# Separate statistics tile for the final block's normalization in the expert phase's tail

A Trainium2 kernel in raw Bass, reviewed for correctness before it was run.

## The reference

~~~python
import math
import jax, jax.numpy as jnp
from jax import lax
import numpy as np
D_MODEL = 1024
BATCH = 1
SEQ = 2048
DEPTH = 1
HEAD_DIM = 64
DIFF_HEADS = 4
DIFF_V_DIM = 2 * HEAD_DIM
SWA_Q_HEADS = 8
SWA_KV_HEADS = 2
SWA_GROUP = SWA_Q_HEADS // SWA_KV_HEADS
WINDOW = 128
Q_BLOCK = 128
ROPE_THETA = 10000.0
N_GROUPS = 4
EXPERTS_PER_GROUP = 8
N_EXPERTS = N_GROUPS * EXPERTS_PER_GROUP
TOP_K_IN_GROUP = 2
EXPERT_FF = 512
EXPERT_BLOCK = 256
EPS = 1e-6
NEG = -1e30
DIFF_QK_COLS = DIFF_HEADS * 2 * HEAD_DIM
DIFF_V_COLS = DIFF_HEADS * DIFF_V_DIM
SWA_Q_COLS = SWA_Q_HEADS * HEAD_DIM
SWA_KV_COLS = SWA_KV_HEADS * HEAD_DIM
IN_COLS = 2 * DIFF_QK_COLS + DIFF_V_COLS + SWA_Q_COLS + 2 * SWA_KV_COLS
MIX_WIDTH = DIFF_V_COLS + SWA_Q_COLS
SPLITS = [DIFF_QK_COLS, 2 * DIFF_QK_COLS, 2 * DIFF_QK_COLS + DIFF_V_COLS,
          2 * DIFF_QK_COLS + DIFF_V_COLS + SWA_Q_COLS,
          2 * DIFF_QK_COLS + DIFF_V_COLS + SWA_Q_COLS + SWA_KV_COLS]
kernel_name = "hymba_diffattn_swasink_hiermoe"
def rms_norm(x, g):
    xf = x.astype(jnp.float32)
    y = xf * lax.rsqrt(jnp.mean(xf * xf, axis=-1, keepdims=True) + EPS)
    return (y * g.astype(jnp.float32)).astype(x.dtype)
def rope_tables(seq):
    inv = 1.0 / (ROPE_THETA ** (jnp.arange(0, HEAD_DIM, 2, dtype=jnp.float32) / HEAD_DIM))
    ang = jnp.arange(seq, dtype=jnp.float32)[:, None] * inv[None, :]
    return jnp.cos(ang), jnp.sin(ang)
def apply_rope(x, cos, sin):
    half = x.shape[-1] // 2
    shape = (1, x.shape[1]) + (1,) * (x.ndim - 3) + (half,)
    c = cos.reshape(shape).astype(x.dtype)
    s = sin.reshape(shape).astype(x.dtype)
    x1, x2 = x[..., :half], x[..., half:]
    return jnp.concatenate([x1 * c - x2 * s, x1 * s + x2 * c], axis=-1)
def diff_attention(q, k, v, lam, subln_g, lambda_init):
    B, S = q.shape[0], q.shape[1]
    nq = S // Q_BLOCK
    scale = HEAD_DIM ** -0.5
    qb = q.reshape(B, nq, Q_BLOCK, DIFF_HEADS, 2, HEAD_DIM).transpose(1, 0, 2, 3, 4, 5)
    kpos = jnp.arange(S)
    def block(args):
        qblk, i = args
        s = jnp.einsum('bqhcd,bkhcd->bhcqk', qblk, k).astype(jnp.float32) * scale
        qpos = i * Q_BLOCK + jnp.arange(Q_BLOCK)
        causal = kpos[None, :] <= qpos[:, None]
        p = jax.nn.softmax(jnp.where(causal, s, NEG), axis=-1)
        a = p[:, :, 0] - lam * p[:, :, 1]
        return jnp.einsum('bhqk,bkhd->bqhd', a.astype(v.dtype), v)
    o = lax.map(block, (qb, jnp.arange(nq)))
    o = o.transpose(1, 0, 2, 3, 4).reshape(B, S, DIFF_HEADS, DIFF_V_DIM)
    o = rms_norm(o, subln_g) * (1.0 - lambda_init)
    return o.reshape(B, S, DIFF_V_COLS)
def swa_sink_attention(q, k, v, sinks):
    B, S = q.shape[0], q.shape[1]
    nb = S // WINDOW
    scale = HEAD_DIM ** -0.5
    qb = q.reshape(B, nb, WINDOW, SWA_KV_HEADS, SWA_GROUP, HEAD_DIM)
    def with_prev(t):
        t = t.reshape(B, nb, WINDOW, SWA_KV_HEADS, HEAD_DIM)
        prev = jnp.concatenate([jnp.zeros_like(t[:, :1]), t[:, :-1]], axis=1)
        return jnp.concatenate([prev, t], axis=2)
    kw, vw = with_prev(k), with_prev(v)
    s = jnp.einsum('bnqkgd,bnjkd->bnkgqj', qb, kw).astype(jnp.float32) * scale
    qi = jnp.arange(WINDOW)[:, None]
    kj = jnp.arange(2 * WINDOW)[None, :]
    rel = qi + WINDOW - kj
    band = (rel >= 0) & (rel < WINDOW)
    blk = jnp.arange(nb)[:, None, None]
    valid = band[None] & ((blk * WINDOW + kj[None] - WINDOW) >= 0)
    s = jnp.where(valid[None, :, None, None], s, NEG)
    sink = jnp.broadcast_to(
        sinks.astype(jnp.float32).reshape(SWA_KV_HEADS, SWA_GROUP)[None, None, :, :, None, None],
        s.shape[:-1] + (1,))
    p = jax.nn.softmax(jnp.concatenate([s, sink], axis=-1), axis=-1)[..., :-1]
    o = jnp.einsum('bnkgqj,bnjkd->bnqkgd', p.astype(v.dtype), vw)
    return o.reshape(B, S, SWA_Q_COLS)
def hier_moe(xn, w_rg, b_rg, w_re, b_re, w_gate, w_up, w_down):
    B, S, D = xn.shape
    T = B * S
    xt = xn.reshape(T, D)
    pg = jax.nn.softmax((xt @ w_rg).astype(jnp.float32) + b_rg.astype(jnp.float32), axis=-1)
    p_top, g_idx = lax.top_k(pg, 1)
    el = ((xt @ w_re).astype(jnp.float32) + b_re.astype(jnp.float32)).reshape(T, N_GROUPS, EXPERTS_PER_GROUP)
    el_sel = jnp.take_along_axis(el, g_idx[:, :, None], axis=1)[:, 0]
    v2, i2 = lax.top_k(el_sel, TOP_K_IN_GROUP)
    gates = jax.nn.softmax(v2, axis=-1) * p_top
    expert_id = (g_idx * EXPERTS_PER_GROUP + i2).astype(jnp.int32)
    A = T * TOP_K_IN_GROUP
    NB = -(-A // EXPERT_BLOCK) + N_EXPERTS
    P = NB * EXPERT_BLOCK
    e_flat = expert_id.reshape(A)
    g_flat = gates.reshape(A)
    tok_flat = jnp.arange(A, dtype=jnp.int32) // TOP_K_IN_GROUP
    order = jnp.argsort(e_flat)
    e_s, g_s, tok_s = e_flat[order], g_flat[order], tok_flat[order]
    counts = jnp.bincount(e_flat, length=N_EXPERTS).astype(jnp.int32)
    start = jnp.cumsum(counts) - counts
    padded = ((counts + EXPERT_BLOCK - 1) // EXPERT_BLOCK) * EXPERT_BLOCK
    pad_end = jnp.cumsum(padded)
    pad_start = pad_end - padded
    dest = pad_start[e_s] + (jnp.arange(A, dtype=jnp.int32) - start[e_s])
    slot_tok = jnp.full((P,), T, jnp.int32).at[dest].set(tok_s)
    slot_gate = jnp.zeros((P,), jnp.float32).at[dest].set(g_s)
    block_start = jnp.arange(NB, dtype=jnp.int32) * EXPERT_BLOCK
    block_expert = jnp.minimum(jnp.searchsorted(pad_end, block_start, side='right'),
                               N_EXPERTS - 1).astype(jnp.int32)
    x_pad = jnp.concatenate([xt, jnp.zeros((1, D), xt.dtype)], axis=0)
    xs = x_pad[slot_tok].reshape(NB, EXPERT_BLOCK, D)
    def run_block(args):
        xb, e = args
        h = jax.nn.silu(xb @ w_gate[e]) * (xb @ w_up[e])
        return h @ w_down[e]
    ys = lax.map(run_block, (xs, block_expert)).reshape(P, D)
    out = jnp.zeros((T + 1, D), jnp.float32).at[slot_tok].add(ys.astype(jnp.float32) * slot_gate[:, None])[:T]
    return out.reshape(B, S, D).astype(xn.dtype)
def setup_inputs(seed: int = 0) -> dict:
    key = jax.random.key(seed)
    ks = jax.random.split(key, 20)
    f32 = jnp.float32
    L, D = DEPTH, D_MODEL
    nrm = lambda k, shape, s: jax.random.normal(k, shape, f32) * s
    return {
        "x": nrm(ks[0], (BATCH, SEQ, D), 1.0),
        "norm1_g": 1.0 + nrm(ks[1], (L, D), 0.05),
        "w_in": nrm(ks[2], (L, D, IN_COLS), D ** -0.5),
        "lambda_q1": nrm(ks[3], (L, HEAD_DIM), 0.1),
        "lambda_k1": nrm(ks[4], (L, HEAD_DIM), 0.1),
        "lambda_q2": nrm(ks[5], (L, HEAD_DIM), 0.1),
        "lambda_k2": nrm(ks[6], (L, HEAD_DIM), 0.1),
        "subln_g": 1.0 + nrm(ks[7], (L, DIFF_V_DIM), 0.05),
        "sinks": nrm(ks[8], (L, SWA_Q_HEADS), 0.5),
        "w_out": nrm(ks[9], (L, MIX_WIDTH, D), MIX_WIDTH ** -0.5),
        "norm2_g": 1.0 + nrm(ks[10], (L, D), 0.05),
        "w_router_group": nrm(ks[11], (L, D, N_GROUPS), D ** -0.5),
        "b_router_group": nrm(ks[12], (L, N_GROUPS), 0.01),
        "w_router_expert": nrm(ks[13], (L, D, N_EXPERTS), D ** -0.5),
        "b_router_expert": nrm(ks[14], (L, N_EXPERTS), 0.01),
        "w_gate": nrm(ks[15], (L, N_EXPERTS, D, EXPERT_FF), D ** -0.5),
        "w_up": nrm(ks[16], (L, N_EXPERTS, D, EXPERT_FF), D ** -0.5),
        "w_down": nrm(ks[17], (L, N_EXPERTS, EXPERT_FF, D), EXPERT_FF ** -0.5),
        "final_g": 1.0 + nrm(ks[18], (D,), 0.05),
    }
def reference(x, norm1_g, w_in, lambda_q1, lambda_k1, lambda_q2, lambda_k2, subln_g, sinks,
              w_out, norm2_g, w_router_group, b_router_group, w_router_expert, b_router_expert,
              w_gate, w_up, w_down, final_g):
    B, S, D = x.shape
    cos, sin = rope_tables(S)
    for l in range(DEPTH):
        lambda_init = 0.8 - 0.6 * math.exp(-0.3 * l)
        n1 = rms_norm(x, norm1_g[l])
        qkv = n1 @ w_in[l]
        dq, dk, dv, sq, sk, sv = jnp.split(qkv, SPLITS, axis=-1)
        dq = apply_rope(dq.reshape(B, S, DIFF_HEADS, 2, HEAD_DIM), cos, sin)
        dk = apply_rope(dk.reshape(B, S, DIFF_HEADS, 2, HEAD_DIM), cos, sin)
        dv = dv.reshape(B, S, DIFF_HEADS, DIFF_V_DIM)
        lam = (jnp.exp(jnp.sum(lambda_q1[l].astype(jnp.float32) * lambda_k1[l].astype(jnp.float32)))
               - jnp.exp(jnp.sum(lambda_q2[l].astype(jnp.float32) * lambda_k2[l].astype(jnp.float32)))
               + lambda_init)
        o_diff = diff_attention(dq, dk, dv, lam, subln_g[l], lambda_init)
        sq = apply_rope(sq.reshape(B, S, SWA_Q_HEADS, HEAD_DIM), cos, sin)
        sk = apply_rope(sk.reshape(B, S, SWA_KV_HEADS, HEAD_DIM), cos, sin)
        sv = sv.reshape(B, S, SWA_KV_HEADS, HEAD_DIM)
        o_swa = swa_sink_attention(sq, sk, sv, sinks[l])
        x = x + jnp.concatenate([o_diff, o_swa], axis=-1) @ w_out[l]
        n2 = rms_norm(x, norm2_g[l])
        x = x + hier_moe(n2, w_router_group[l], b_router_group[l], w_router_expert[l],
                         b_router_expert[l], w_gate[l], w_up[l], w_down[l])
    return rms_norm(x, final_g)
_drawn_inputs = setup_inputs
def setup_inputs(seed=0):
    import zlib
    import numpy as np
    out = dict(_drawn_inputs(seed))
    spreads = {}
    factors = {'lambda_q2': 200.0,
     'sinks': 25.583,
     'b_router_group': 3.837,
     'b_router_expert': 3.902,
     'lambda_q1': 2.896}
    for name, (base, spread) in spreads.items():
        noise = np.random.default_rng([zlib.crc32(name.encode()), seed]).standard_normal(out[name].shape)
        drawn = base * np.exp(spread * noise) if base else spread * noise
        out[name] = __import__('jax').numpy.asarray(drawn.astype(out[name].dtype))
    for name, factor in factors.items():
        out[name] = (out[name] * factor).astype(out[name].dtype)
    return out
~~~

## The kernel before

This version passed the check below.

Parts that the change does not touch are left out, as marked.

~~~python
import math
from contextlib import ExitStack
import numpy as np
import concourse.bass as bass
from concourse import mybir
F32 = mybir.dt.float32
F32R = mybir.dt.float32r
BF16 = mybir.dt.bfloat16
I32 = mybir.dt.int32
ALU = mybir.AluOpType
ACT = mybir.ActivationFunctionType
AX = mybir.AxisListType
P = 128
D = 1024
KD = D // P
SEQ = 2048
TILES = SEQ // P
HD = 64
DIFF_HEADS = 4
SWA_HEADS = 8
KV_HEADS = 2
IN_COLS = 2304
ROPE_HEADS = 26
QK_BLOCKS = ROPE_HEADS // 2
V_COLS = 640
EPS = 1e-6
NEG = -1e30
# ... lines 28 to 46 left out
def projection(nc, sem, x, xT, norm1_g, w_in, rope, ident_d, ident, power, passed, qk_d, v_d):
    with ExitStack() as ctx:
        def sb(name, shape, dt=F32):
            return ctx.enter_context(nc.sbuf_tensor(name, shape, dt))
        def ps(name, shape):
            return ctx.enter_context(nc.psum_tensor(name, shape, F32))
# ... lines 53 to 79 left out
        RAWS = len(raw)
        PIECE = P
        W_PIECES = IN_COLS // PIECE
# ... lines 83 to 106 left out
        GROUPS = [(0, 512, 0, 8, 0, 0), (512, 512, 8, 8, 2, 1), (1024, 512, None, 0, 0, 2),
                  (1536, 512, 16, 8, 0, 3), (2048, 256, 24, 2, 2, 1)]
        BATCH = [(0, 4), (4, 4), (8, 4), (12, 1)]
        with nc.Block() as block:
# ... lines 111 to 223 left out
            def _(dve):
# ... lines 225 to 238 left out
                def tile(t, s):
# ... lines 240 to 242 left out
                    LOWS = ((4, 7), (7, 11), (11, 16), (16, W_PIECES), (W_PIECES, W_PIECES))
# ... lines 244 to 279 left out
            def _(pool):
# ... lines 281 to 307 left out
                pool.memset(power[:, 0:1], -0.5).then_inc(power_ready, 1)
                pool.memset(power[:, 1:2], EPS).then_inc(power_ready, 1)
                pool.wait_ge(power_ready, 2)
                pool.wait_ge(gain_in, 16)
# ... lines 312 to 355 left out
WO_PARTS = 4
WO_SPLITS = KD * WO_PARTS
def attention(nc, sem, qk_d, v_d, lambdas, sinks, ident, passed, masks_d, o_d, mix_d, acc_d, n2_d, slots_d, empty_d,
              w_out, wo_hi, wo_lo, wo_raw, wo_split):
    LAG = 6
    RING = 7
    BUFS = 3
    KEEP = 2
    TURNED = 3
    CHUNK = 512
    DV = 2 * HD
    CHUNKS = SEQ // CHUNK
    PAIRS_SWA = SWA_HEADS // 2
    Q0, K0, V0 = 2 * DIFF_HEADS, 2 * DIFF_HEADS + PAIRS_SWA, DIFF_HEADS * DV
    DIFF_ORDER = [(h, i) for h in range(DIFF_HEADS - 1) for i in range(TILES)]
    DIFF_ORDER += [(DIFF_HEADS - 1, i) for i in range(2, TILES)] + [(DIFF_HEADS - 1, i) for i in range(2)]
    WORK = sum(i + 1 for _, i in DIFF_ORDER)
# ... lines 373 to 379 left out
    STEPS = []
# ... lines 381 to 388 left out
    N = len(STEPS)
    ROWS = len(ORDER)
    DIFF = [n for n in range(N) if STEPS[n][0] == "diff"]
    NEEDS = {min(n for n in DIFF if STEPS[n][1] == h and STEPS[n][2] * P // CHUNK >= c): (h, c)
             for h in range(DIFF_HEADS) for c in range(CHUNKS)}
    FIRST = {m: min(n for n in range(N) if STEPS[n][5] == m) for m in range(ROWS)}
    LAST = {m: max(n for n in range(N) if STEPS[n][5] == m) for m in range(ROWS)}
    ENDS = {n: m for m, n in LAST.items()}
    STATS = [7 if ORDER[m][0] == "window" else 6 if LAST[m] > FIRST[m] else 1 for m in range(ROWS)]
    STAT_END = [sum(STATS[:m + 1]) for m in range(ROWS)]
    LONG = [m for m in range(ROWS) if LAST[m] > FIRST[m]]
    OPENS = [ORDER[m][0] == "window" or ORDER[m][2] % 2 == 0 for m in range(ROWS)]
    OUTPUT = [sum(OPENS[:m + 1]) - 1 for m in range(ROWS)]
    CLOSES = {LAST[m]: m for m in range(ROWS) if ORDER[m][0] == "window" or ORDER[m][2] % 2 == 1}
    PLACE = [sum(OPENS[k] and ORDER[k][0] == ORDER[m][0] for k in range(m + 1)) - 1 for m in range(ROWS)]
    assert len(CLOSES) == OUTPUT[-1] + 1 and all(n % 2 == 1 for n in CLOSES)
    POOLED = set()
    COMBINED = [sum(n in DIFF and n not in POOLED for n in range(u + 1)) for u in range(N)]
    HALVED = [sum(n in POOLED for n in range(u + 1)) for u in range(N)]
    SLOTS = N + LAG + 4
    LAMBDA_INIT = 0.8 - 0.6 * math.exp(-0.3 * 0)
    LAMBDA_AT = 3
    assert RING > LAG > LAMBDA_AT + 1
    with ExitStack() as ctx:
        def sb(name, shape, dt=F32):
            return ctx.enter_context(nc.sbuf_tensor(name, shape, dt))
        def ps(name, shape):
            return ctx.enter_context(nc.psum_tensor(name, shape, F32))
# ... lines 417 to 457 left out
        LOAD = 5 * 16
        swa_in = [sem("p2_swa_in0"), sem("p2_swa_in1")]
        SWA_LOAD = 7 * 16
# ... lines 461 to 482 left out
        with nc.Block() as block:
# ... lines 484 to 547 left out
            def _(act):
# ... lines 549 to 555 left out
                def exp(n, c):
                    w = STEPS[n][4]
                    act.activation(prob[:, n % RING, c, 0:w], score[:, n % BUFS, c, 0:w], ACT.Exp,
                                   bias=nmax[:, c, n:n + 1], accum_out=part[:, c, n:n + 1]).then_inc(score_free, 1)
                for n in range(SLOTS):
                    if ENDS.get(n - 1) in LONG:
# ... lines 562 to 598 left out
            def _(pool):
# ... lines 600 to 608 left out
                for u in range(N):
# ... lines 610 to 613 left out
                    if kind == "window":
                        pool.tensor_tensor(slot, slot, scale[:, :, u:u + 1].to_broadcast([P, 2, w]), ALU.mult).then_inc(scaled, 1)
                        if 1 <= t <= KD:
                            split_w((t - 1) * WO_PARTS + u - FIRST[m])
                        continue
                    ins = pool.tensor_scalar(slot[:, 1, :], slot[:, 1, :], scale[:, 1, u:u + 1], lam[:, 5:6], ALU.mult, ALU.mult)
                    if u not in POOLED:
                        ins.then_inc(scaled, 1)
                        continue
                    pool.tensor_scalar(slot[:, 0, :], slot[:, 0, :], scale[:, 0, u:u + 1], None, ALU.mult).then_inc(halved, 1)
                    pool.wait_ge(halved, HALVED[u])
                    pool.tensor_tensor(slot[:, 0, :], slot[:, 0, :], slot[:, 1, :], ALU.add).then_inc(scaled, 1)
            @block.vector
            def _(dve):
                dve.wait_ge(const_in, 16)
                dve.tensor_copy(masks[:, :, :], masks_f).then_inc(mask_ready, 1)
                def lambda_sums():
# ... lines 631 to 634 left out
                    dve.wait_ge(sink_in, 16)
                    dve.tensor_scalar(nsink[:, :], sink[:, :], -1.0, None, ALU.mult).then_inc(sink_ready, 1)
                    dve.wait_ge(lam_step, 1)
                    dve.tensor_reduce(lam[:, 0:2], lam_prod[:, :, :], AX.X, ALU.add).then_inc(lam_step, 1)
                def lambda_difference():
                    dve.wait_ge(lam_step, 3)
# ... lines 641 to 646 left out
                def row_maximum(m):
                    a, b, end = FIRST[m], LAST[m] + 1, STAT_END[m]
                    dve.wait_ge(max_ready, b)
                    if ORDER[m][0] == "window":
# ... lines 651 to 653 left out
                        dve.tensor_tensor(below[:, 0, :, :], nrow_swa[:, :, :], nmax[:, :, a:b], ALU.subtract)\
                            .then_inc(stat_step, 1)
                        dve.tensor_tensor(below[:, 1, :, :], nrow_swa[:, :, :], by_pair(sink), ALU.add).then_inc(stat_step, 1)
                    else:
                        dve.tensor_reduce(nrow[:, :, m:m + 1], nmax[:, :, a:b], AX.X, ALU.min).then_inc(stat_step, 1)
# ... lines 659 to 661 left out
                def row_scale(m):
# ... lines 663 to 666 left out
                    if m not in LONG:
                        dve.reciprocal(scale[:, :, a:b], part[:, :, a:b]).then_inc(stat_step, 1)
                        return
                    if ORDER[m][0] == "window":
                        dve.tensor_tensor(under[:, :, a:b], part[:, :, a:b], exps[:, 0, :, :], ALU.mult).then_inc(stat_step, 1)
                        dve.wait_ge(stat_step, end - 3)
                        dve.tensor_tensor(total_swa[:, :, :], under[:, :, a:b], exps[:, 1, :, :], ALU.add).then_inc(stat_step, 1)
                        dve.wait_ge(stat_step, end - 2)
                        dve.reciprocal(inv_swa[:, :, :], total_swa[:, :, :]).then_inc(stat_step, 1)
                        dve.wait_ge(stat_step, end - 1)
                        dve.tensor_tensor(scale[:, :, a:b], exps[:, 0, :, :], inv_swa[:, :, :], ALU.mult).then_inc(stat_step, 1)
                        return
                    dve.tensor_tensor(under[:, :, a:b], part[:, :, a:b], fac[:, :, a:b], ALU.mult).then_inc(stat_step, 1)
                    dve.wait_ge(stat_step, end - 3)
                    dve.tensor_reduce(total[:, :, m:m + 1], under[:, :, a:b], AX.X, ALU.add).then_inc(stat_step, 1)
                    dve.wait_ge(stat_step, end - 2)
                    dve.reciprocal(inv[:, :, m:m + 1], total[:, :, m:m + 1]).then_inc(stat_step, 1)
                    dve.wait_ge(stat_step, end - 1)
                    dve.tensor_tensor(scale[:, :, a:b], fac[:, :, a:b], inv[:, :, m:m + 1].to_broadcast([P, 2, b - a]),
                                      ALU.mult).then_inc(stat_step, 1)
                for n in range(SLOTS):
                    if n == LAMBDA_AT:
# ... lines 689 to 694 left out
                    if 0 <= u < N and u in DIFF and u not in POOLED:
                        w = STEPS[u][4]
                        dve.wait_ge(scaled, u + 1)
                        dve.scalar_tensor_tensor(out=prob[:, u % RING, 0, 0:w], in0=prob[:, u % RING, 0, 0:w],
                                                 scalar=scale[:, 0, u:u + 1], in1=prob[:, u % RING, 1, 0:w],
                                                 op0=ALU.mult, op1=ALU.add).then_inc(a_ready, 1)
                    if n < N:
                        w = STEPS[n][4]
# ... lines 703 to 708 left out
            def _(pe):
# ... lines 710 to 713 left out
                def scores(n):
# ... lines 715 to 744 left out
                    mm.then_inc(score_ready, 1)
                def blocks(u):
                    w = STEPS[u][4]
                    return [(c, b) for c in range(2 if STEPS[u][0] == "window" else 1) for b in range(w // P)]
# ... lines 749 to 786 left out
N_GROUPS = 4
N_EXPERTS = 32
PER_GROUP = N_EXPERTS // N_GROUPS
LOGITS = N_GROUPS + N_EXPERTS
SLOT_BLOCKS = SEQ // P
LISTED = N_EXPERTS * SLOT_BLOCKS
def output_projection(nc, sem, x, o_d, mix_d, wo_hi, wo_lo, wo_raw, wo_split, subln_g, norm2_g, w_rg, b_rg, w_re, b_re,
                      ident, power, tables_d, n2_d, acc_d, slots_d, starts, ends, w_d, wg, wu,
                      hi_ready, lo_ready, next_raw, raw_in):
    LAMBDA_INIT = 0.8 - 0.6 * math.exp(-0.3 * 0)
    DV = 2 * HD
    DK = DIFF_HEADS
    G, E = N_GROUPS, N_EXPERTS
    PAD = 8
    TOPK = 2
    EARLY = 8
    LAST = TILES - 1
    with ExitStack() as ctx:
        def sb(name, shape, dt=F32):
            return ctx.enter_context(nc.sbuf_tensor(name, shape, dt))
        def ps(name, shape):
            return ctx.enter_context(nc.psum_tensor(name, shape, F32))
# ... lines 809 to 908 left out
        CONSTS = 16 * 5
        CHOOSE = 12
        PLACE = 12
        PLACED = TILES * PLACE
        with nc.Block() as block:
            @block.vector
            def _(dve):
# ... lines 916 to 920 left out
                def normalize(t, s):
                    dve.wait_ge(rstd_ready, t + 1)
                    if t >= 2:
                        dve.wait_ge(n2_turned, t - 1)
                        dve.wait_ge(stored[s], 16 * (t // 2))
                    dve.scalar_tensor_tensor(out=n2[:, s, :], in0=h[:, s, :], scalar=rstd[:, s:s + 1], in1=g_bc[:, :],
                                             op0=ALU.mult, op1=ALU.mult).then_inc(n2_ready, 1)
                def sub_norm(t, s):
                    dve.wait_ge(orstd_ready, t + 1)
# ... lines 930 to 949 left out
                def choose(t, s):
# ... lines 951 to 953 left out
                    if t >= 2:
                        dve.wait_ge(gate_exp, 2 * t - 2)
                    dve.tensor_tensor(lg[:, s, 0:G], lg_ps[t][:, 0:G], br_sb[:, 0:G], ALU.add).then_inc(choose_step, 1)
                    dve.tensor_tensor(lg[:, s, PAD:], lg_ps[t][:, G:], br_sb[:, G:], ALU.add).then_inc(lg_taken, 1)
                    dve.wait_ge(choose_step, base + 1)
                    dve.tensor_reduce(ngmax[:, s:s + 1], lg[:, s, 0:G], AX.X, ALU.max, negate=True)\
# ... lines 960 to 969 left out
                    dve.wait_ge(lg_taken, t + 1)
                    dve.tensor_tensor(el[:, :], lg[:, s, PAD:], other[:, :], ALU.add).then_inc(choose_step, 1)
                    dve.wait_ge(choose_step, base + 7)
                    dve.max(top[:, s, :], el[:, :]).then_inc(choose_step, 1)
# ... lines 974 to 985 left out
                def place(t, s):
# ... lines 987 to 999 left out
                    with nc.allow_low_precision(reason="ranks are integers below SEQ"):
                        dve.tensor_reduce(rank[:, :], prod[:, :, :], AX.X, ALU.add).then_inc(place_step, 1)
                    dve.wait_ge(place_step, base + 5)
                    dve.tensor_scalar(rank_block[:, :], rank[:, :], 7, None, ALU.arith_shift_right).then_inc(place_step, 1)
                    dve.scalar_tensor_tensor(out=place_to[:, :], in0=rank[:, :], scalar=float(LISTED), in1=home[:, :],
                                             op0=ALU.mult, op1=ALU.add).then_inc(place_step, 1)
                    dve.scalar_tensor_tensor(out=pair[:, t, :, 2].bitcast(I32), in0=later[:, :], scalar=float(SEQ),
                                             in1=consts[:, 2, t:t + 1].to_broadcast([P, TOPK]),
                                             op0=ALU.mult, op1=ALU.add).then_inc(place_step, 1)
                    dve.wait_ge(place_step, base + 8)
                    dve.scalar_tensor_tensor(out=dest[:, t, :], in0=rank_block[:, :], scalar=1.0 - P * LISTED,
                                             in1=place_to[:, :], op0=ALU.mult, op1=ALU.add).then_inc(place_step, 1)
                    dve.wait_ge(gate_exp, 2 * t + 2)
                    dve.scalar_tensor_tensor(out=den[:, :], in0=vexp[:, s:s + 1], scalar=1.0, in1=gsum[:, s:s + 1],
                                             op0=ALU.add, op1=ALU.mult).then_inc(place_step, 1)
                    dve.wait_ge(place_step, base + 10)
                    dve.reciprocal(pair[:, t, 0, 1:2], den[:, :]).then_inc(place_step, 1)
# ... lines 1017 to 1019 left out
                def block_table():
                    dve.wait_ge(counted, TILES + 1)
                    dve.tensor_scalar(count_i[0:E, :], count_ps, float(P - 1), None, ALU.add).then_inc(place_step, 1)
                    dve.wait_ge(place_step, PLACED + 1)
                    dve.tensor_scalar(nb_i[0:E, :], count_i[0:E, :], 7, None, ALU.arith_shift_right)\
# ... lines 1025 to 1030 left out
                    dve.tensor_copy(starts[0:1, :], start_row[:, :]).then_inc(place_step, 1)
                    dve.tensor_scalar(end_row[:, :], start_row[:, 1:], -1.0, None, ALU.add).then_inc(place_step, 1)
                    dve.wait_ge(place_step, PLACED + 6)
                    dve.tensor_copy(ends[0:1, :], end_row[:, :])
                low_swa(0, 0)
                dve.wait_ge(early_in, 16)
                dve.tensor_scalar(go[:, :], go_bc[:, :], 1.0 - LAMBDA_INIT, None, ALU.mult).then_inc(go_ready, 1)
                dve.wait_ge(go_ready, 1)
                sub_norm(0, 0)
# ... lines 1040 to 1072 left out
            def _(act):
                def square_o(t, s):
# ... lines 1075 to 1079 left out
                    for hd in range(DK):
                        act.activation(osq[:, hd, :], o_raw[:, s, hd, :], ACT.Square, scale=1.0 / math.sqrt(DV),
                                       accum_out=oss[:, s, hd:hd + 1]).then_inc(oss_ready, 1)
                def high_swa(t, s):
                    if t == 0:
# ... lines 1085 to 1098 left out
                def gate_exps(t, s):
# ... lines 1100 to 1104 left out
                    act.activation(gexp[:, :], lg[:, s, 0:G], ACT.Exp, bias=ngmax[:, s:s + 1],
                                   accum_out=gsum[:, s:s + 1]).then_inc(gate_exp, 1)
                    act.activation(vexp[:, s:s + 1], top[:, s, 0:1], ACT.Exp, bias=top[:, s, 1:2], scale=-1.0)\
                        .then_inc(gate_exp, 1)
# ... lines 1109 to 1113 left out
                for t in range(TILES):
# ... lines 1115 to 1124 left out
                    act.activation(sq[:, :], h[:, s, :], ACT.Square, scale=1.0 / math.sqrt(D),
                                   accum_out=ss[:, s:s + 1]).then_inc(ss_ready, 1)
                    if t + 2 < TILES:
                        square_o(t + 2, s)
# ... lines 1129 to 1137 left out
            def _(pool):
# ... lines 1139 to 1157 left out
                for t in range(TILES):
                    s = t % 2
                    pool.wait_ge(ss_ready, t + 1)
                    pool.tensor_tensor(var[:, s:s + 1], ss[:, s:s + 1], power[:, 1:2], ALU.add).then_inc(var_ready, 1)
                    pool.wait_ge(var_ready, t + 1)
                    pool.tensor_tensor(rstd[:, s:s + 1], var[:, s:s + 1], power[:, 0:1], ALU.pow)\
                        .then_inc(rstd_ready, 1)
                    if t + 2 < TILES:
                        sub_root(t + 2, s)
# ... lines 1167 to 1247 left out
            def _(sp):
# ... lines 1249 to 1259 left out
                load_x(1, 1)
                sp.dma_start(g_bc[:, :], row_broadcast(norm2_g, D)).then_inc(const_in, 16)
                sp.dma_start(wr_sb[:, :, 0:N_GROUPS], w_rg.rearrange("(k p) n -> p k n", p=P)).then_inc(const_in, 16)
                sp.dma_start(wr_sb[:, :, N_GROUPS:], w_re.rearrange("(k p) n -> p k n", p=P)).then_inc(const_in, 16)
# ... lines 1264 to 1295 left out
MAX_TOK = 1e30
BLOCKS = 64
FF = 512
KF = FF // P
PIECES = 12
PW = 1024
PAIRS = PIECES // 2
EARLY_PIECES = 8
HALF = FF // 2
# ... lines 1305 to 1321 left out
    return raw[:, k, :].rearrange("p (a b) -> p a b", a=(2, 4, 1)[k // 4])
FIRST_LOADS = [(0, j) for j in range(EARLY_PIECES // 2, PAIRS)] + [(1, j) for j in range(EARLY_PIECES // 2)]
def load_pair(eng, w_d, raw, raw_in, e, j):
    eng.dma_start(raw[:, 2 * j:2 * j + 2, :].rearrange("p a b -> p (a b)")
                  .rearrange("p (a b) -> p a b", a=(4, 8, 2)[j // 2]), source_pair(w_d, e, j)).then_inc(raw_in[j], 16)
def experts(nc, sem, n2_d, acc_d, slots_d, empty_d, final_g, power, out, w_gate, w_up, w_down, ident, passed, wg, wu, starts, ends, hi_ready,
            lo_ready, raw, raw_in):
    SIGNALLED = [0, 1, 2, 4, 6, 8, 9, 10]
    W_D = (w_gate, w_up, w_down)
    with ExitStack() as ctx:
        def sb(name, shape, dt=F32):
            return ctx.enter_context(nc.sbuf_tensor(name, shape, dt))
        def ps(name, shape):
            return ctx.enter_context(nc.psum_tensor(name, shape, F32))
        wd = [sb(f"wd_{part}", [P, KF, D], F32R) for part in ("hi", "lo")]
        slots = sb("slots6", [P, LISTED, 3])
        fetch = sb("fetch6", [P, 1], I32)
        own = sb("own6", [P, 3])
        g_bc = sb("gf_bc", [P, D])
        whole = sb("whole6", [P, D])
        sq = sb("sq6", [P, D], BF16)
        ss = sb("ss6", [P, 1])
        var = sb("var6", [P, 1])
        rstd = sb("rstd6", [P, 1])
        final = sb("final6", [P, D])
        whole_at = sb("whole_at6", [P, 1], I32)
        final_at = sb("final_at6", [P, 1], I32)
        x = sb("x6", [P, D])
        xT_hi = sb("xT_hi", [P, KD, P], F32R)
        xT_lo = sb("xT_lo", [P, KD, P], F32R)
        hid = sb("hid", [P, FF])
        hT_hi = sb("hT_hi", [P, KF, P], F32R)
        hT_lo = sb("hT_lo", [P, KF, P], F32R)
        y = sb("y6", [P, D])
        warm = sb("warm6", [P, 1])
        xT_ps = ps("xT_ps", [P, KD, P])
        g_ps = ps("g_ps", [P, FF])
        u_ps = ps("u_ps", [P, 2, FF])
        y_ps = ps("y_ps", [P, 2, 512])
        piece_used = sem("p6_piece_used")
        fetch_ready = sem("p6_fetch_ready")
        own_ready = sem("p6_own_ready")
        x_in = sem("p6_x_in")
        x_turned = sem("p6_x_turned")
        xT_ready = sem("p6_xT_ready")
        xT_split = sem("p6_xT_split")
        g_done = sem("p6_g_done")
        u_done = sem("p6_u_done")
        silu_ready = sem("p6_silu_ready")
# ... lines 1371 to 1414 left out
        HI = (wg[0], wu[0], wd[0])
        LO = (wg[1], wu[1], wd[1])
        with nc.Block() as block:
            @block.sync
            def _(sp):
                sp.dma_start(g_bc[:, :], row_broadcast(final_g, D)).then_inc(g_in, 16)
                for j in range(EARLY_PIECES // 2, PAIRS):
                    sp.wait_ge(*lo_there(0, 2 * j + 1))
# ... lines 1423 to 1428 left out
            def _(pool):
# ... lines 1430 to 1432 left out
                def gather(b, row):
# ... lines 1434 to 1437 left out
                    pool.indirect_dma_start(x[:, :], None, n2_d,
                                            bass.IndirectOffsetOnAxis(ap=fetch[:, :], axis=0)).then_inc(x_in, 16)
                def add(b):
                    pool.wait_ge(own_ready, b + 1)
                    pool.wait_ge(y_ready, b + 1)
                    pool.sem_inc(passed, 1)
                    pool.indirect_dma_start(acc_d, bass.IndirectOffsetOnAxis(ap=own[:, 0:1].bitcast(I32), axis=0),
                                            y[:, :], None, compute_op=ALU.add).then_inc(own_free, 16)
                def fetch_whole(b):
                    pool.wait_ge(at_ready, b * 2 + 6)
                    pool.wait_ge(final_ready, b + 2)
                    pool.sem_inc(passed, 1)
                    pool.indirect_dma_start(whole[:, :], None, acc_d,
                                            bass.IndirectOffsetOnAxis(ap=whole_at[:, :], axis=0),
                                            bounds_check=SEQ - 1, oob_is_err=False).then_inc(whole_in, 16)
                def scale(b):
                    pool.wait_ge(ss_ready, b + 1)
                    pool.wait_ge(rstd_ready, b + 1)
                    pool.tensor_tensor(var[:, :], ss[:, :], power[:, 1:2], ALU.add).then_inc(var_ready, 1)
                    pool.wait_ge(var_ready, b + 1)
                    pool.wait_ge(final_ready, b + 1)
                    pool.tensor_tensor(rstd[:, :], var[:, :], power[:, 0:1], ALU.pow).then_inc(rstd_ready, 1)
                def store(b):
                    pool.wait_ge(stored, b * 16 + 16)
# ... lines 1462 to 1489 left out
                               slots_d.rearrange("(p b) c -> p (b c)", p=P)).then_inc(own_free, 16)
                pool.dma_start(own[:, :], empty_d.rearrange("(p b) c -> p b c", p=P)[:, 0, :]).then_inc(own_free, 16)
                pool.memset(y[:, :], 0.0).then_inc(y_ready, 1)
                pool.wait_ge(own_free, 32)
                gather(0, 0)
                pool.memset(whole[:, :], 0.0).then_inc(at_ready, 1)
                pool.memset(final[:, :], 0.0).then_inc(at_ready, 1)
                pool.tensor_copy(whole_at[:, :], own[:, 2:3].bitcast(I32)).then_inc(at_ready, 1)
                pool.tensor_copy(final_at[:, :], own[:, 2:3].bitcast(I32)).then_inc(at_ready, 1)
                pool.wait_ge(at_ready, 4)
                pool.indirect_dma_start(whole[:, :], None, acc_d, bass.IndirectOffsetOnAxis(ap=whole_at[:, :], axis=0),
                                        bounds_check=SEQ - 1, oob_is_err=False).then_inc(whole_in, 16)
                pool.indirect_dma_start(out, bass.IndirectOffsetOnAxis(ap=final_at[:, :], axis=0), final[:, :], None,
                                        bounds_check=SEQ - 1, oob_is_err=False).then_inc(stored, 16)
                pool.sem_inc(own_ready, 1)
                over_experts(pool, one_block)
                blocks = block_count(pool)
                pool.wait_ge(x_in, blocks * 16 + 16)
                pool.wait_ge(x_turned, blocks + 2)
                pool.wait_ge(own_ready, blocks + 1)
                pool.sem_inc(passed, 1)
                pool.indirect_dma_start(x[:, :], None, acc_d,
                                        bass.IndirectOffsetOnAxis(ap=own[:, 0:1].bitcast(I32), axis=0)).then_inc(last_in, 16)
                scale(blocks)
                store(blocks)
                pool.wait_ge(last_step, 2)
                pool.tensor_tensor(var[:, :], ss[:, :], power[:, 1:2], ALU.add).then_inc(last_step, 1)
                pool.wait_ge(last_step, 3)
                pool.tensor_tensor(rstd[:, :], var[:, :], power[:, 0:1], ALU.pow).then_inc(last_step, 1)
                pool.wait_ge(last_step, 5)
                pool.indirect_dma_start(out, bass.IndirectOffsetOnAxis(ap=own[:, 2:3].bitcast(I32), axis=0), x[:, :], None,
                                        bounds_check=SEQ - 1, oob_is_err=False).then_inc(last_stored, 16)
                pool.wait_ge(stored, blocks * 16 + 32)
                pool.wait_ge(last_stored, 16)
            @block.scalar
            def _(act):
                def square(b):
                    act.wait_ge(whole_in, b * 16 + 16)
                    act.wait_ge(rstd_ready, b + 1)
                    act.activation(sq[:, :], whole[:, :], ACT.Square, scale=1.0 / math.sqrt(D),
                                   accum_out=ss[:, :]).then_inc(ss_ready, 1)
                def copy_xT(b):
                    act.wait_ge(x_turned, b + 2)
                    act.copy(xT_hi[:, :, :], xT_ps[:, :, :]).then_inc(xT_ready, 1)
                def copy_hT(b, half):
                    act.wait_ge(h_turned, b * 2 + (half + 2))
                    src = g_ps if half == 0 else u_ps[:, 0, :]
                    act.copy(hT_hi[:, 2 * half:2 * half + 2, :], src[:, 0:HALF].rearrange("p (k n) -> p k n", k=2))\
                        .then_inc(hT_ready, 1)
                def one_block(b, e, replaced, here, after):
                    def highs(*ks):
                        if replaced:
                            for k in ks:
# ... lines 1543 to 1548 left out
                    act.wait_ge(g_done, b + 1)
                    act.wait_ge(h_turned, b * 2 + 1)
                    act.activation(hid[:, :], g_ps[:, :], ACT.Silu).then_inc(silu_ready, 1)
                    highs(3, 4, 5)
                    copy_hT(b, 0)
                    copy_hT(b, 1)
                    copy_xT(b + 1)
                    highs(6, 7, 8, 9, 10)
                    act.wait_ge(y_done, b + 1)
                    act.wait_ge(own_ready, b + 2)
                    act.activation(y[:, :], y_ps[:, :, :].rearrange("p a b -> p (a b)"), ACT.Copy,
                                   scale=own[:, 1:2]).then_inc(y_ready, 1)
                    highs(11)
                act.activation(warm[:, :], ident[:, 0:1], ACT.Silu)
                for k in range(EARLY_PIECES, PIECES):
                    act.wait_ge(raw_in[k // 2], 16)
                    act.copy(piece(HI, k), raw_piece(raw, k)).then_inc(hi_ready, 1)
                copy_xT(0)
                act.sem_inc(rstd_ready, 1)
                act.sem_inc(final_ready, 1)
                over_experts(act, one_block)
                blocks = block_count(act)
                square(blocks)
                act.wait_ge(last_step, 1)
                act.wait_ge(rstd_ready, blocks + 2)
                act.sem_inc(passed, 1)
                act.activation(sq[:, :], x[:, :], ACT.Square, scale=1.0 / math.sqrt(D), accum_out=ss[:, :]).then_inc(last_step, 1)
            @block.vector
            def _(dve):
                def low(e, k):
                    dve.wait_ge(*hi_there(e, k))
                    dve.tensor_tensor(piece(LO, k), raw_piece(raw, k), piece(HI, k), ALU.subtract)\
                        .then_inc(lo_ready, 1)
                def split_xT(b):
                    dve.wait_ge(xT_ready, b + 1)
                    dve.tensor_tensor(xT_lo[:, :, :], xT_ps[:, :, :], xT_hi[:, :, :], ALU.subtract)\
                        .then_inc(xT_split, 1)
                def split_hT(b, half):
                    dve.wait_ge(hT_ready, b * 2 + (half + 1))
                    src = g_ps if half == 0 else u_ps[:, 0, :]
                    dve.tensor_tensor(hT_lo[:, 2 * half:2 * half + 2, :],
                                      src[:, 0:HALF].rearrange("p (k n) -> p k n", k=2),
                                      hT_hi[:, 2 * half:2 * half + 2, :], ALU.subtract).then_inc(hT_split, 1)
                def normalize(b):
                    dve.wait_ge(rstd_ready, b + 2)
                    dve.wait_ge(stored, b * 16 + 16)
                    dve.scalar_tensor_tensor(out=final[:, :], in0=whole[:, :], scalar=rstd[:, :], in1=g_bc[:, :],
                                             op0=ALU.mult, op1=ALU.mult).then_inc(final_ready, 1)
                def hidden(b, half):
                    dve.wait_ge(u_done, b * 2 + (half + 1))
                    cols = slice(half * HALF, (half + 1) * HALF)
# ... lines 1600 to 1603 left out
                        if replaced:
                            for k in ks:
                                low(e + 1, k)
                    lows(0, 1, 2)
                    normalize(b)
                    dve.wait_ge(silu_ready, b + 1)
                    hidden(b, 0)
                    lows(3)
                    hidden(b, 1)
                    split_hT(b, 0)
                    split_hT(b, 1)
                    split_xT(b + 1)
                    lows(4, 5, 6, 7, 8, 9, 10, 11)
                for k in range(EARLY_PIECES, PIECES):
                    low(0, k)
                split_xT(0)
                dve.wait_ge(g_in, 16)
                over_experts(dve, one_block)
                blocks = block_count(dve)
                dve.wait_ge(last_in, 16)
                dve.wait_ge(y_ready, blocks + 1)
                dve.tensor_tensor(x[:, :], x[:, :], y[:, :], ALU.add).then_inc(last_step, 1)
                normalize(blocks)
                dve.wait_ge(last_step, 4)
                dve.scalar_tensor_tensor(out=x[:, :], in0=x[:, :], scalar=rstd[:, :], in1=g_bc[:, :], op0=ALU.mult, op1=ALU.mult)\
                    .then_inc(last_step, 1)
            @block.tensor
            def _(pe):
                def turn_x(b):
                    pe.wait_ge(x_in, b * 16 + 16)
                    for k in range(KD):
                        mm = pe.transpose(xT_ps[:, k, :], x[:, k * P:(k + 1) * P], ident[:, :])
                    mm.then_inc(x_turned, 1)
                def turn_h(b, half):
                    pe.wait_ge(hid_ready, b * 2 + (half + 1))
                    out = g_ps if half == 0 else u_ps[:, 0, :]
                    for k in range(2):
                        at = (2 * half + k) * P
                        mm = pe.transpose(out[:, k * P:(k + 1) * P], hid[:, at:at + P], ident[:, :])
                    mm.then_inc(h_turned, 1)
                def one_block(b, e, replaced, here, after):
                    def used(mm, k):
                        if replaced and k in SIGNALLED:
                            mm.then_inc(piece_used, 1)
                    pe.wait_ge(xT_split, b + 1)
                    for k in range(KD):
                        if k % 2 == 0:
                            pe.wait_ge(*lo_there(e, k // 2))
                        mm = split_product(pe, g_ps[:, :], xT_hi[:, k, :], xT_lo[:, k, :], wg[0][:, k, :],
# ... lines 1653 to 1689 left out
def build(nc, x, xT, norm1_g, w_in, lambda_q1, lambda_k1, lambda_q2, lambda_k2, subln_g, sinks, w_out, norm2_g,
          w_router_group, b_router_group, w_router_expert, b_router_expert, w_gate, w_up, w_down, final_g,
          rope, ident, masks, tables, empty, out):
    qk_d = nc.dram_tensor("qk_scratch", [2, QK_BLOCKS, P, SEQ], F32).ap()
    v_d = nc.dram_tensor("v_scratch", [SEQ, V_COLS], F32).ap()
    o_d = nc.dram_tensor("o_scratch", [SEQ, DIFF_HEADS * 2 * HD], F32).ap()
    mix_d = nc.dram_tensor("mix_scratch", [SWA_HEADS // 2, P, SEQ], F32).ap()
    n2_d = nc.dram_tensor("n2_scratch", [SEQ + P, D], F32).ap()
    acc_d = nc.dram_tensor("acc_scratch", [SEQ + P, D], F32).ap()
    slots_d = nc.dram_tensor("slots_scratch", [P * LISTED, 3], F32).ap()
    with ExitStack() as ctx:
        def sb(name, shape, dt=F32):
            return ctx.enter_context(nc.sbuf_tensor(name, shape, dt))
        def sem(name):
            return ctx.enter_context(nc.semaphore(name))
# ... lines 1705 to 1708 left out
        with ExitStack() as held:
            with ExitStack() as wo:
                def right(name, shape, dt=F32):
                    return wo.enter_context(nc.sbuf_tensor(name, shape, dt, side="right"))
                wo_raw = held.enter_context(nc.sbuf_tensor("wo_raw", [P, 2, D], F32, side="right"))
# ... lines 1714 to 1718 left out
                def kept(name, shape, dt=F32):
                    return held.enter_context(nc.sbuf_tensor(name, shape, dt))
# ... lines 1721 to 1727 left out
                def next_raw():
                    wo.close()
                    raw.append(held.enter_context(nc.sbuf_tensor("raw_pieces", [P, PIECES, PW], F32, side="right")))
# ... lines 1731 to 1758 left out
_INS = ["x", "norm1_g", "w_in", "lambda_q1", "lambda_k1", "lambda_q2", "lambda_k2", "subln_g", "sinks", "w_out",
        "norm2_g", "w_router_group", "b_router_group", "w_router_expert", "b_router_expert", "w_gate", "w_up",
        "w_down", "final_g"]
def kernel(**inputs):
# ... lines 1763 to 1766 left out
    def declare(name, a):
        arrays[f"in_{name}"] = a
        args[name] = nc.dram_tensor(f"in_{name}", a.shape, mybir.dt.from_np(a.dtype), kind="ExternalInput").ap()
# ... lines 1770 to 1776 left out
    out = nc.dram_tensor("out_0", [SEQ, D], F32, kind="ExternalOutput").ap()
# ... lines 1778 to 1781 left out
~~~

## The change

The last expert block's rows take their RMS statistic from a new three-column tile, `last_stat`, instead of reusing `ss`, `var` and `rstd` from the running normalization. With the statistic kept apart, ScalarE no longer waits for `rstd_ready` before squaring the last rows. Pool computes the last root before it stores the preceding block, so the two final normalizations overlap and the kernel's tail gets shorter.

~~~diff
--- before.py
+++ after.py
@@ -1342,8 +1342,9 @@
         sq = sb("sq6", [P, D], BF16)
         ss = sb("ss6", [P, 1])
         var = sb("var6", [P, 1])
         rstd = sb("rstd6", [P, 1])
+        last_stat = sb("last_stat6", [P, 3])
         final = sb("final6", [P, D])
         whole_at = sb("whole_at6", [P, 1], I32)
         final_at = sb("final_at6", [P, 1], I32)
         x = sb("x6", [P, D])
@@ -1510,13 +1511,13 @@
                 pool.sem_inc(passed, 1)
                 pool.indirect_dma_start(x[:, :], None, acc_d,
                                         bass.IndirectOffsetOnAxis(ap=own[:, 0:1].bitcast(I32), axis=0)).then_inc(last_in, 16)
                 scale(blocks)
+                pool.wait_ge(last_step, 2)
+                pool.tensor_tensor(last_stat[:, 1:2], last_stat[:, 0:1], power[:, 1:2], ALU.add).then_inc(last_step, 1)
+                pool.wait_ge(last_step, 3)
+                pool.tensor_tensor(last_stat[:, 2:3], last_stat[:, 1:2], power[:, 0:1], ALU.pow).then_inc(last_step, 1)
                 store(blocks)
-                pool.wait_ge(last_step, 2)
-                pool.tensor_tensor(var[:, :], ss[:, :], power[:, 1:2], ALU.add).then_inc(last_step, 1)
-                pool.wait_ge(last_step, 3)
-                pool.tensor_tensor(rstd[:, :], var[:, :], power[:, 0:1], ALU.pow).then_inc(last_step, 1)
                 pool.wait_ge(last_step, 5)
                 pool.indirect_dma_start(out, bass.IndirectOffsetOnAxis(ap=own[:, 2:3].bitcast(I32), axis=0), x[:, :], None,
                                         bounds_check=SEQ - 1, oob_is_err=False).then_inc(last_stored, 16)
                 pool.wait_ge(stored, blocks * 16 + 32)
@@ -1569,11 +1570,9 @@
                 over_experts(act, one_block)
                 blocks = block_count(act)
                 square(blocks)
                 act.wait_ge(last_step, 1)
-                act.wait_ge(rstd_ready, blocks + 2)
-                act.sem_inc(passed, 1)
-                act.activation(sq[:, :], x[:, :], ACT.Square, scale=1.0 / math.sqrt(D), accum_out=ss[:, :]).then_inc(last_step, 1)
+                act.activation(sq[:, :], x[:, :], ACT.Square, scale=1.0 / math.sqrt(D), accum_out=last_stat[:, 0:1]).then_inc(last_step, 1)
             @block.vector
             def _(dve):
                 def low(e, k):
                     dve.wait_ge(*hi_there(e, k))
@@ -1624,9 +1623,9 @@
                 dve.wait_ge(y_ready, blocks + 1)
                 dve.tensor_tensor(x[:, :], x[:, :], y[:, :], ALU.add).then_inc(last_step, 1)
                 normalize(blocks)
                 dve.wait_ge(last_step, 4)
-                dve.scalar_tensor_tensor(out=x[:, :], in0=x[:, :], scalar=rstd[:, :], in1=g_bc[:, :], op0=ALU.mult, op1=ALU.mult)\
+                dve.scalar_tensor_tensor(out=x[:, :], in0=x[:, :], scalar=last_stat[:, 2:3], in1=g_bc[:, :], op0=ALU.mult, op1=ALU.mult)\
                     .then_inc(last_step, 1)
             @block.tensor
             def _(pe):
                 def turn_x(b):
~~~

## The check

The check is the build for the chip, then a run in the instruction-level simulator with its race detector on. The run must end, and the outputs must be finite and agree with the reference within bounds. The ways it can end:

A. it passes
B. a data race: two accesses to the same memory (SBUF, PSUM or DRAM) that nothing orders, a PSUM bank conflict among them
C. a semaphore race: a wait that different increments can meet, or an increment or clear that is not ordered with a wait and can change what the wait sees
D. deadlock or hang: instructions wait on each other for ever, whether the build finds the cycle, the simulator stops, or the run times out
E. NaN or inf turns up in an output or on the way
F. wrong values: finite, but they differ from the reference by more than the check allows
G. a read of memory that was never written or still holds another tile's data, or an access out of bounds
H. the build refuses the kernel: no space, an operand or instruction that the hardware rules do not allow, or a check of the builder such as low-precision accumulation
I. the chip stops the program with an error

## The review, before the run

**`last_stat`.**
- ScalarE writes column 0 through `accum_out` and raises `last_step` to 2.
- Pool waits for 2, writes column 1 (3), waits for 3, and writes column 2 (4).
- VectorE waits for 4 before reading `last_stat[:, 2:3]`.
- Each column is written once and read after its wait. The tile needs no initial value, because `ss` was also first written by an accumulator output.

**`last_step`.** The increments are VectorE 1, ScalarE 2, Pool 3 and 4, VectorE 5. Each follows a wait on the previous one, so no wait can be met by a different increment.

**Deadlock.**
- Pool now waits for `last_step` 2 before `store(blocks)`. That needs ScalarE's `square(blocks)` and VectorE's add into `x`.
- The add needs `last_in` 16, whose gather is issued before `scale(blocks)`, and `y_ready` at `blocks + 1`. Neither depends on the moved store.
- VectorE's `normalize(blocks)` waits for `rstd_ready` at `blocks + 2`, which `scale(blocks)` raises, and `stored` at `blocks * 16 + 16`, which earlier stores supply. It then waits for 4, which Pool reaches without the store. There is no cycle.

**`ss`, `var`, `rstd`.** After `square(blocks)` and `scale(blocks)` none of them is rewritten. The old hazards on them, including `normalize(blocks)` reading `rstd`, are gone.

**`x`.** VectorE adds into it (1), ScalarE reads it (2), VectorE scales it after 4, and the output DMA waits for 5. All of this is ordered.

**Space and operands.** Twelve more bytes per partition are small beside the megabyte-scale weight tiles. The `[P, 1]` slices are legal in the same places as the former tiles. No PSUM is touched.

**Numerics.** The chain of square, add EPS, power −0.5 and multiply by gain is unchanged.

**`sq`, the least trusted place.** `square(blocks)` writes the whole of `sq[:, :]` and signals `ss_ready`. The next activation on ScalarE writes the whole of `sq[:, :]` again. It used to wait for `rstd_ready` at `blocks + 2`. Only `scale(blocks)` gives that value, after waiting for `ss_ready` at `blocks + 1`. The removed wait therefore also ordered the second write of `sq` behind completion of the first.

What remains is `act.wait_ge(last_step, 1)`. Tracing it back:
- VectorE's add waits for `last_in` 16 and `y_ready` at `blocks + 1`.
- The last `y_ready` increment comes from ScalarE's activation in the last expert block, which is issued before `square(blocks)`.
- `last_in` comes from a gather Pool issues before `scale(blocks)` waits for `ss_ready`.

So `last_step` 1 can be reached without `square(blocks)` having completed. No semaphore path joins the two writes of `sq`; only ScalarE's program order does. The accumulator now has its own column, but the discarded full-width output is still shared.

Whether this fails depends on whether the detector accepts program order for two overlapping writes by one engine. The code in these places does not rely on it:
- `scale` waits on Pool's own `rstd_ready` before reusing `var`.
- The scratch output `osq[:, hd, :]` gets a separate slice per head.
- Inside the loop, `square(b)` waits for `rstd_ready` at `b + 1`, so its successive writes of `sq` are ordered.

The bytes of `sq` are never read, so values would be right in either case. A strict race detector would still report two unordered writes. A wait on `ss_ready` at `blocks + 1`, or a second scratch tile, would close it.

Chances: A 0.34, B 0.59, C 0.02, D 0.02, E 0.005, F 0.01, G 0.005, H 0.01, I 0.00.

Forecast: B

## The result

The version failed with a data race.

~~~text
RaceCondition: Single-core race (core 0)
WRITE(sq6) without proper synchronization with prior op WRITE(sq6) which is Activation instruction #1799, but this WRITE is only synchronized with Activation instructions through #1798.
Prior Instruction I-15246 : ACT Activation wait:S[p6_rstd_ready]>=R[Activation_tmp_15243] out=[dt.bfloat16@sq6_set:[[1024, 128], [1, 1024]], dt.float32@ss6_set:[[1, 128], [1, 1]]] in=[dt.float32@whole6_set:[[1024, 128], [1, 1024]], 0, 0.03125, 0] func=ActivationFunctionType.Square  update:S[p6_ss_ready]++1
Current Instruction I-15248 : ACT Activation wait:S[p6_last_step]>=1 out=[dt.bfloat16@sq6_set:[[1024, 128], [1, 1024]], dt.float32@last_stat6_set:[[3, 128], [1, 1]]] in=[dt.float32@x6_set:[[1024, 128], [1, 1024]], 0, 0.03125, 0] func=ActivationFunctionType.Square  update:S[p6_last_step]++1
~~~

## The repair

A later version passed the same check. Against the failing version:

~~~diff
--- before.py
+++ after.py
@@ -1565,18 +1565,20 @@
                     act.wait_ge(raw_in[k // 2], 16)
                     act.copy(piece(HI, k), raw_piece(raw, k)).then_inc(hi_ready, 1)
                 copy_xT(0)
                 act.sem_inc(rstd_ready, 1)
                 act.sem_inc(final_ready, 1)
                 over_experts(act, one_block)
                 blocks = block_count(act)
                 square(blocks)
                 act.wait_ge(last_step, 1)
+                act.wait_ge(ss_ready, blocks + 1)
+                act.sem_inc(passed, 1)
                 act.activation(sq[:, :], x[:, :], ACT.Square, scale=1.0 / math.sqrt(D), accum_out=last_stat[:, 0:1]).then_inc(last_step, 1)
             @block.vector
             def _(dve):
                 def low(e, k):
                     dve.wait_ge(*hi_there(e, k))
                     dve.tensor_tensor(piece(LO, k), raw_piece(raw, k), piece(HI, k), ALU.subtract)\
                         .then_inc(lo_ready, 1)
                 def split_xT(b):
                     dve.wait_ge(xT_ready, b + 1)
~~~

## Why

The fault is a write after write on the scratch tile `sq`, by ScalarE alone. `square(blocks)` issues an activation with output `sq[:, :]` and accumulator `ss[:, :]`, and raises `ss_ready`. The next ScalarE activation squares `x[:, :]` into the same `sq[:, :]`. The change gave this second activation its own accumulator, `last_stat[:, 0:1]`, but left its full-width output on the shared tile.

Before the change, the second activation stood behind `act.wait_ge(rstd_ready, blocks + 2)`. ScalarE raises `rstd_ready` once at the start, and each `scale(b)` raises it once more. The value `blocks + 2` therefore comes from `scale(blocks)`, which first executes `pool.wait_ge(ss_ready, b + 1)`. That wait is met when `square(blocks)` completes. The removed line thus protected `ss` and, by the same chain, ordered the two writes of `sq`.

After the change only `act.wait_ge(last_step, 1)` is left. VectorE raises `last_step` to 1 with its add into `x`, after waiting for `last_in` 16 and `y_ready` at `blocks + 1`. Pool issues the gather behind `last_in` before `scale(blocks)`. The last `y_ready` increment comes from an activation that ScalarE issues before `square(blocks)`. Neither wait carries the completion of `square(blocks)`.

The message matches. The prior instruction reads `whole6`, writes `sq6` and `ss6`, and updates `p6_ss_ready`: that is `square`. The current one reads `x6`, writes `sq6` and `last_stat6`, and waits only for `p6_last_step` at 1. The detector credits it with Activation instructions through #1798, while the prior write is #1799. Program order on one engine did not count as synchronization between the two writes.

In the repair, `act.wait_ge(ss_ready, blocks + 1)` removes the race. The activation of `square(blocks)` raises `ss_ready` to that value when it completes, so the second write starts only after the first has finished. This is a real ordering and does not merely hide the report. It cannot deadlock, because the increment belongs to an activation that ScalarE issued earlier. It also keeps the purpose of the change: ScalarE no longer waits for Pool's add and power in `scale(blocks)`.

`act.sem_inc(passed, 1)` orders nothing between the two writes. Pool makes the like call after groups of waits elsewhere in the kernel, and the change had deleted ScalarE's call here. What it is needed for is not settled: no run has the new wait without it, and parts of the code are left out.

A second scratch tile for the last square would also remove the overlap. That is not run.

## On a chip

Probably only the checker objects: no printed line of the expert phase reads `sq`, so it would not matter which of the two writes landed last. This rests on the code, parts of which are left out. The Trainium skill's VectorE page (VectorE: DVE Perf Modes) does measure stale same-engine reads after a write where no semaphore stands between two operations, so a missing wait on one engine can matter where a tile is read. It does not measure two writes as here.

## The review in hindsight

The review was right, and the step that decided it was asking what the deleted `rstd_ready` wait had ordered besides `ss`. It followed `blocks + 2` back through `scale(blocks)` to `ss_ready`. It then showed that `last_step` 1 can be reached through `last_in` and `y_ready` alone, so `square(blocks)` need not have completed.

It also looked at the activation's full output as well as the new accumulator, and so found `sq` still shared. The wait it proposed, `ss_ready` at `blocks + 1`, is the one in the repair.

The doubt it kept was whether the detector accepts program order on one engine, and the run settled that it does not for these two ScalarE writes. One supporting remark was weak: the separate slices of `osq` per head say little, since lines around the reuse of `osq` from tile to tile are left out.

## What to carry to other kernels

Before deleting a wait because its named buffer is no longer shared, list everything the wait ordered through the chain behind it, including same-engine writes of scratch tiles. An activation used for its accumulator still writes its full output, so giving it a new `accum_out` does not separate it from the previous one. In this check, two overlapping ScalarE writes of one SBUF tile, with no semaphore path from the first one's completion, were reported as a race even though no printed line reads the tile.
